# A change to a kernel

A Trainium2 kernel in Tile. Each change is traced through the code before it is run; then its result is given, and at the end why.

## The inputs

From the reference program:

~~~python
D_MODEL = 1024
BATCH = 1
SEQ = 1024
DEPTH = 1
N_META = 16
BLOCK = 128
WINDOW = 128
HEAD_DIM = 64
A_HEADS = D_MODEL // 256
A_V_DIM = 2 * HEAD_DIM
A_WIDTH = A_HEADS * A_V_DIM
B_HEADS = D_MODEL // 128
B_KV_HEADS = max(1, B_HEADS // 4)
B_GROUP = B_HEADS // B_KV_HEADS
B_WIDTH = B_HEADS * HEAD_DIM
D_FF = -(-8 * D_MODEL // (3 * 256)) * 256
EPS = 1e-6
QA_W = A_HEADS * 2 * HEAD_DIM
KA_W = A_HEADS * 2 * HEAD_DIM
VA_W = A_WIDTH
QB_W = B_WIDTH
KB_W = B_KV_HEADS * HEAD_DIM
VB_W = B_KV_HEADS * HEAD_DIM
GATE_W = D_MODEL
PROJ_W = QA_W + KA_W + VA_W + QB_W + KB_W + VB_W + 2 * GATE_W
kernel_name = "hybrid_diffattn_swa_gated_encoder"
_drawn_inputs = setup_inputs
def setup_inputs(seed: int = 0) -> dict:
    key = jax.random.key(seed)
    ks = jax.random.split(key, 20)
    def w(k, shape, fan_in):
        return jax.random.normal(k, shape, jnp.float32) * (fan_in ** -0.5)
    def gain(k, shape):
        return 1.0 + 0.02 * jax.random.normal(k, shape, jnp.float32)
    return {
        "x": jax.random.normal(ks[0], (BATCH, SEQ, D_MODEL), jnp.float32),
        "meta_tokens": jax.random.normal(ks[1], (N_META, D_MODEL), jnp.float32),
        "norm_mix": gain(ks[2], (DEPTH, D_MODEL)),
        "w_in": w(ks[3], (DEPTH, D_MODEL, PROJ_W), D_MODEL),
        "lambda_q1": 0.1 * jax.random.normal(ks[4], (DEPTH, HEAD_DIM), jnp.float32),
        "lambda_k1": 0.1 * jax.random.normal(ks[5], (DEPTH, HEAD_DIM), jnp.float32),
        "lambda_q2": 0.1 * jax.random.normal(ks[6], (DEPTH, HEAD_DIM), jnp.float32),
        "lambda_k2": 0.1 * jax.random.normal(ks[7], (DEPTH, HEAD_DIM), jnp.float32),
        "subln_gain": gain(ks[8], (DEPTH, A_V_DIM)),
        "sink_logits": 0.5 * jax.random.normal(ks[9], (DEPTH, B_HEADS), jnp.float32),
        "w_branch_a": w(ks[10], (DEPTH, A_WIDTH, D_MODEL), A_WIDTH),
        "w_branch_b": w(ks[11], (DEPTH, B_WIDTH, D_MODEL), B_WIDTH),
        "w_out": w(ks[12], (DEPTH, D_MODEL, D_MODEL), D_MODEL),
        "norm_ffn": gain(ks[13], (DEPTH, D_MODEL)),
        "w_ff_gate": w(ks[14], (DEPTH, D_MODEL, D_FF), D_MODEL),
        "w_ff_up": w(ks[15], (DEPTH, D_MODEL, D_FF), D_MODEL),
        "w_ff_down": w(ks[16], (DEPTH, D_FF, D_MODEL), D_FF),
        "norm_final": gain(ks[17], (D_MODEL,)),
    }
def setup_inputs(seed=0):
    import zlib
    import numpy as np
    out = dict(_drawn_inputs(seed))
    spreads = {}
    factors = {'norm_mix': 3.231,
     'lambda_k1': 3.904,
     'lambda_q2': 4.143,
     'subln_gain': 6.242,
     'sink_logits': 64.0,
     'norm_ffn': 3.974,
     'norm_final': 8.264}
    for name, (base, spread) in spreads.items():
        noise = np.random.default_rng([zlib.crc32(name.encode()), seed]).standard_normal(out[name].shape)
        drawn = base * np.exp(spread * noise) if base else spread * noise
        out[name] = __import__('jax').numpy.asarray(drawn.astype(out[name].dtype))
    for name, factor in factors.items():
        out[name] = (out[name] * factor).astype(out[name].dtype)
    return out
~~~

## The kernel

This version passes the check below. Parts that the changes do not touch are left out, as marked.

~~~python
from contextlib import ExitStack
from itertools import chain
import concourse.bass as bass
import concourse.tile as tile
from concourse import mybir
from concourse.masks import make_identity
from concourse._compat import with_exitstack
F32 = mybir.dt.float32
F32R = mybir.dt.float32r
BF16 = mybir.dt.bfloat16
I32 = mybir.dt.int32
AF = mybir.ActivationFunctionType
# ... lines 13 to 16 left out
P = 128
S = 1024
D = 1024
NM = 16
L = S + NM
DC = D // P
NT = S // P
HD = 64
AH = 4
BH = 8
BG = 2
FF = 2816
NF = FF // P
EPS = 1e-6
LAMBDA_INIT = 0.2
FAR = 1e32
SC = 5
N_WAIT = 3
PP2 = 2
COMBINE_POOL = (0, 1, 2, 3)
SLOTS = "sgsgsngsgsstntnt"
S_BUFS = (2, 2)
AT_BUFS = 2
G_BUFS = 2
GK_BUFS = 3
GR_BUFS = 5
# ... lines 43 to 49 stand in the diff
QK_BUFS = 3
W_BUFS = 2
X_BUFS = 2
T_LAG = 1
V_AT = 2
E_STEPS = 1
# ... lines 56 to 62 stand in the diff
NJ = NF // 2
SCHED = dict(schedule_with_timeline_sim=True)
C_QA, C_KA, C_VA, C_QB, C_KB, C_VB, C_GA, C_GB = 0, 512, 1024, 1536, 2048, 2176, 2304, 3328
@with_exitstack
def encoder_block(ctx: ExitStack, tc: tile.TileContext, x, meta, norm_mix, w_in, lq1, lk1, lq2, lk2,
                  subln, sink, w_ba, w_bb, w_o, norm_ffn, w_g, w_u, w_d, norm_final, out, dbg=None):
    nc = tc.nc
    x = x[0]
    out = out[0]
    w_in, w_ba, w_bb, w_o = w_in[0], w_ba[0], w_bb[0], w_o[0]
    w_g, w_u, w_d = w_g[0], w_u[0], w_d[0]
    def f32(ap):
        return ap.bitcast(F32)
    def pool(name, side="left", space=None, bufs=1):
        kw = {} if space is None else {"space": space}
        if space is not DRAM:
            kw["reuse_waits"] = "tile"
        cm = tc.tile_pool(name=name, bufs=bufs, side=side, **kw)
        p = cm.__enter__()
        return p, lambda: cm.__exit__(None, None, None)
# ... lines 83 to 85 left out
    def bank(p, tag, name, bufs):
        return p.tile([P, 512], F32, tag=tag, name=name, bufs=bufs)
    qa_d = [dram.tile([2, P, S], F32, name=f"qa_d{h}") for h in range(AH)]
    ka_d = [dram.tile([2, P, L], F32, name=f"ka_d{h}") for h in range(AH)]
    va_d = [dram.tile([P, 2, 9, P], F32, name=f"va_d{h}") for h in range(AH)]
    g_d = [dram.tile([P, S], F32, name=f"g_d{i}") for i in range(16)]
    ts_d = {p: dram.tile([P, 2, 4, 512], F32, name=f"ts_d{p}") for p in (5, 6, 7, 4)}
    ws_d = [dram.tile([P, 4, 4, P], F32, name=f"ws_d{k}") for k in range(8)]
    ya_d = [dram.tile([P, S], F32, name=f"ya_d{h}") for h in range(4)]
    yb_d = [dram.tile([2 * P, S], F32, name=f"yb_d{g}") for g in range(BG)]
# ... lines 96 to 101 left out
    def split(hi, lo, src, lo_eng):
        nc.scalar.activation(hi, src, AF.Copy)
        lo_eng.tensor_tensor(lo, src, f32(hi), ALU.subtract)
    def rstd_of(ss, n, parts, name):
        r = small.tile([P, 1], F32, tag="rstd", name=name)
        nc.gpsimd.tensor_scalar(r[:parts], ss, 1.0 / n, EPS, ALU.mult, ALU.add)
        nc.gpsimd.tensor_tensor(r[:parts], r[:parts], neg_half[:parts, 0:1], ALU.pow)
        return r
    def row(p, src, n, name):
        t = p.tile([P, n], F32, name=name, bufs=1)
        nc.sync.dma_start(t, src.broadcast_to([P, n]))
        return t
    def normed(p, src, parts, gain, name, tag="xn", bufs=2, on_pool=False):
        xn = p.tile([P, D], F32, tag=tag, name=f"xn_{name}", bufs=bufs)
        ss = small.tile([P, 1], F32, tag="ss", name=f"ss_{name}")
        nc.scalar.activation(xn[:parts], src, AF.Square, accum_out=ss[:parts])
        r = rstd_of(ss[:parts], D, parts, f"rstd_{name}")
        if on_pool:
            nc.gpsimd.tensor_scalar(xn[:parts], src, r[:parts], 1.0, ALU.mult, ALU.mult)
            nc.gpsimd.tensor_tensor(xn[:parts], xn[:parts], gain[:parts], ALU.mult)
        else:
            nc.vector.scalar_tensor_tensor(xn[:parts], src, r[:parts], gain[:parts], ALU.mult, ALU.mult)
        return xn
    def transposed(pp, xn, parts, hi, lo, at, name):
        for b in range(2):
            pt = pp(f"ptn_{name}_{b}").rearrange("p (c t) -> p c t", c=4)
            for c in range(4):
                k = 4 * b + c
                nc.tensor.transpose(pt[:, c, :parts], xn[:parts, k * P:(k + 1) * P], ident[:parts, :parts])
            h = hi[:, 4 * b:4 * b + 4, at:at + parts]
            nc.scalar.activation(h, pt[:, :, :parts], AF.Copy)
            nc.vector.tensor_tensor(lo[:, 4 * b:4 * b + 4, at:at + parts], pt[:, :, :parts], f32(h), ALU.subtract)
    acon, close_acon = pool("acon", "right")
    hpool, close_hpool = pool("hpool", "right")
    wpool, close_wpool = pool("wpool", "right")
    stage, close_stage = pool("stage", "right")
    psum2 = None
    psum1, close_psum1 = pool("psum1", space=PSUM)
    def pp_bank(name):
        return bank(psum1, "pp", name, 3 if psum1 is not psum2 else PP2)
    hT_hi = hpool.tile([P, DC, L], F32R, name="hT_hi")
    hT_lo = hpool.tile([P, DC, L], F32R, name="hT_lo")
# ... lines 144 to 149 left out
    def prep(col, name, p=None, lo_eng=None):
        w = wpool.tile([P, DC, P], F32, tag="w", name=f"w_{name}", bufs=2)
        if isinstance(col, tuple):
            for i, k in enumerate(col):
                nc.sync.dma_start(w[:, 4 * i:4 * i + 4], g_weights(k, 1, 0, P))
        else:
            nc.sync.dma_start(w, w_in[:, col:col + P].rearrange("(c p) n -> p c n", p=P))
        if p:
            both = p.tile([P, 2, DC, P], F32R, tag="k0", name=f"wb_{name}", bufs=1)
            wh, wl = both[:, 0], both[:, 1]
        else:
            wh = wpool.tile([P, DC, P], F32R, tag="wh", name=f"wh_{name}", bufs=W_BUFS)
            wl = wpool.tile([P, DC, P], F32R, tag="wl", name=f"wl_{name}", bufs=W_BUFS)
        split(wh, wl, w, lo_eng or nc.gpsimd)
        return wh, wl
# ... lines 165 to 173 left out
    def ensure(n):
        while order and len(prepped) < n:
            col = order.pop(0)
            prepped[col] = prep(col, f"c{col[0] if isinstance(col, tuple) else col}", lo_eng=nc.vector if col in on_vector else None)
    turning_v = []
    def project_steps(col, chunks, name, evac):
        wh, wl = prepped.pop(col)
        terms = [(wh, hT_hi), (wh, hT_lo), (wl, hT_hi)]
        for at, n in chunks:
            ps = pp_bank(f"pp_{name}_{at}")
            for c in range(DC):
                for i, (a, b) in enumerate(terms):
                    nc.tensor.matmul(ps[:, :n], a[:, c, :], b[:, c, at:at + n],
                                     start=(c == 0 and i == 0), stop=(c == DC - 1 and i == 2))
                if c == DC - 1:
                    evac(ps[:, :n], at, n)
                yield
    def project(col, chunks, name, evac):
        ensure(1)
        for i, _ in enumerate(project_steps(col, chunks, name, evac)):
            if i % DC == V_AT and turning_v:
                next(turning_v[0], None)
        ensure(W_BUFS - 1)
    def evac_split(scale, consume):
        def run(ps, at, n):
            st = stage.tile([P, 2, 512], F32R, tag="qk", name="qk_stage", bufs=QK_BUFS)
            hi, lo = st[:, 0, :n], st[:, 1, :n]
            if scale is None:
                nc.scalar.activation(hi, ps, AF.Copy)
                nc.vector.tensor_tensor(lo, ps, f32(hi), ALU.subtract)
            else:
                nc.scalar.activation(hi, ps, AF.Copy, scale=scale)
                nc.vector.scalar_tensor_tensor(lo, ps, scale, f32(hi), ALU.mult, ALU.subtract)
            consume(f32(st), at, n)
        return run
    def project_v(col, name, evac):
        vt = vtpool.tile([P, L + NM], F32, tag="vt", name=f"vt_{name}", bufs=1)
        project(col, K_CHUNKS, name, lambda ps, at, n: nc.scalar.copy(vt[:, at:at + n], ps))
        nc.vector.tensor_copy(vt[:, L:L + NM], vt[:, S:L])
        def turn():
            for b in range(3):
                nb = 4 if b < 2 else 1
                kp = P if b < 2 else 2 * NM
                pt = pp_bank(f"pv_{name}_{b}").rearrange("p (c t) -> p c t", c=4)
                for i in range(nb):
                    k = 4 * b + i
                    nc.tensor.transpose(pt[:kp, i, :], vt[:, k * P:k * P + kp], ident)
                evac(pt[:kp, :nb, :], 4 * b, nb, kp)
# ... lines 222 to 227 left out
    lowpool, close_low = pool("lowpool")
    for tag, size in (("k1", 2304), ("k0", 2080)):
        lowpool.tile([P, size], F32, tag=tag, name=f"{tag}_first", bufs=1)
    vtpool, close_vt = pool("vtpool")
    bpool, close_bpool = pool("bpool")
    kb = [(bpool if g else lowpool).tile([P, 2, NT, 144], F32R, tag=("k1", "kb")[g], name=f"kb{g}", bufs=1) for g in range(BG)]
# ... lines 234 to 238 left out
    def kb_consume(st, at, n):
        b0, nb = at // P, n // P
        for g in range(BG):
            rows = slice(64 * g, 64 * g + 64)
# ... lines 243 to 249 left out
    def vb_evac(pt, k0, nb, kp):
        for g in range(BG):
            src = pt[:, :, 64 * g:64 * g + 64]
# ... lines 253 to 272 left out
    def attend_b(g, t, qb):
        nm = f"{g}_{t}"
# ... lines 275 to 278 left out
        tb = tbx[:, j0:j0 + nb, :].rearrange("p j k -> p (j k)")
# ... lines 280 to 304 left out
        def finish():
            py = bank(psum1, "by", f"bpy_{nm}", 1)
            blocks = [(k, P, (k - b0) * 144) for k in range(b0, b1)] + [(8, P, (t - b0) * 144 + P)]
            for k, kp, o in blocks:
                pt = bank(psum1, "bt", f"bpt_{nm}_{k}", 2).rearrange("p (r t) -> p r t", r=4)
# ... lines 310 to 341 left out
        p, tag, bufs = (vtpool, "vt", 1) if i % 3 == 2 else (bpool, "bs", 2)
# ... lines 343 to 358 left out
    for _ in range(15):
# ... lines 360 to 371 left out
    for _ in range(7):
# ... lines 373 to 452 left out
    def token_sums(c):
        tt = nc.gpsimd.tensor_tensor
        def new(name):
            return tpool.tile([P, 512], F32, tag="ta", name=f"ta{name}_{c}", bufs=3)
        def part(hl, kh, half):
# ... lines 458 to 512 left out
    G_OUT = {2: (0, 0), 5: (1, 1), 3: (0, 1), 1: (0, 0), 6: (0, 1), 7: (1, 1), 4: (1, 0)}
# ... lines 514 to 519 left out
    def g_weights(k, kh, c0, cn):
        at = (C_GB, C_GA)[k // 4] + k % 4 * 256 + c0
        return w_in[kh * 512:kh * 512 + 512, at:at + cn].rearrange("(c p) n -> p c n", p=P)
    raw_s = {}
    def load_s(n):
        k, c = n // 2, n % 2 * 2
        raw = raw_s[n] = tpool.tile([P, 2, 2, 256], F32, tag="to", name=f"gw_{k}_{c}", bufs=2)
        for kh in range(2):
            nc.sync.dma_start(raw[:, kh], g_weights(k, kh, 0, 256)[:, c:c + 2])
    def weight_sums(n):
        k, c = n // 2, n % 2 * 2
        raw, tt = raw_s.pop(n), nc.gpsimd.tensor_tensor
        a11, a21, a12, a22 = (raw[:, i, :, j * P:j * P + P] for i in range(2) for j in range(2))
        out = [tpool.tile([P, 2, 2, P], F32, tag="ta", name=f"gs{j}_{k}_{c}", bufs=3) for j in range(2)]
        s1, s2, s3, s4 = (x[:, i] for x in out for i in range(2))
# ... lines 535 to 540 left out
    def g_place(p, k):
        row, half = G_OUT[p]
        return g_d[2 * k + row][:, half * 512:half * 512 + 512]
    def g_load(n, raw=None):
        p, k = order_g[n]
        if raw is None:
            raw = gpool.tile([P, 512], F32, tag="gr", name=f"gr{p}_{k}", bufs=GR_BUFS)
        raw = raw.rearrange("p (c n) -> p c n", n=P)
# ... lines 549 to 551 left out
    def g_split(n, op=None):
# ... lines 553 to 557 left out
        if p in (1, 6, 7):
            kept = g_kept[p, k] = gpool.tile([P, 512], F32, tag="gk", name=f"gk{p}_{k}", bufs=GK_BUFS)
# ... lines 560 to 624 left out
    for k in range(0, 6, 2):
        ensure(1)
        wh, wl = prepped.pop((k, k + 1))
# ... lines 628 to 669 left out
    gpool, close_gpool = pool("gpool", "right")
# ... lines 671 to 675 left out
    def load_w(raw, o, src):
        nc.sync.dma_start(raw.rearrange("p (c n) -> p c n", n=P), src[:, o * P:(o + 1) * P].rearrange("(c p) n -> p c n", p=P))
    def branch_w(p, o, src, nme, raw=None):
        if raw is None:
            raw = raw_tile(f"wbr{nme}_{o}")[:, 0:512]
            load_w(raw, o, src)
        w = raw.rearrange("p (c n) -> p c n", n=P)
        wh = p.tile([P, 2, 4, P], F32R, tag="wh", name=f"wbh{nme}_{o}", bufs=WB_BUFS)
        split(wh[:, 0], wh[:, 1], w, nc.vector if nme == "a" and o >= 4 else nc.gpsimd)
        return wh
    def branch_mm(ps, w, src, tk):
        for j in range(4):
            for n, (a, b) in enumerate(((0, 0), (0, 1), (1, 0))):
                nc.tensor.matmul(ps, w[:, a, j, :], src(j, b, tk),
                                 start=(j == 0 and n == 0), stop=(j == 3 and n == 2))
    def scores_a(h, t, ld, s):
        slope = 2.0 ** -(2 * (h + 1))
        qs, ks, _ = ld
        nm = f"{h}_{t}"
        mn = small.tile([P, 2, 4], F32, tag="amn", name=f"amn_{nm}")
        dn = small.tile([P, 2], F32, tag="adn", name=f"adn_{nm}")
        u0 = 896 - t * P
        for m in (1, 0):
            s[m] = s0s[t % 2] if m == 0 else apool2.tile([P, L], F32, tag="s1", name=f"as1_{nm}", bufs=S_BUFS[1])
            low = far_a
            for i, (k0, n) in enumerate(A_CHUNKS):
                ps = bank(psum2, "sc", f"aps_{nm}_{m}_{k0}", SC)
# ... lines 703 to 706 left out
                nc.vector.tensor_tensor_reduce(s[m][:, k0:k0 + n], ps[:, :n], far_by, slope, low,
                                               ALU.add, ALU.min, mn[:, m, i:i + 1])
# ... lines 709 to 717 left out
        nc.vector.scalar_tensor_tensor(s[0][:, 0:L], s[0][:, 0:L], dn[:, 0:1], s[1][:, 0:L], ALU.mult, ALU.add)
        nc.vector.tensor_copy(s[0][:, L:L + 2 * NM].rearrange("p (a k) -> p a k", a=2),
                              s[0][:, S:L].unsqueeze(1).broadcast_to([P, 2, NM]))
    def transpose_a(h, t, s, at_):
        i = t % 2
        for b in range(3):
            nb = 4 if b < 2 else 1
            kp = P
            pt = bank(psum2, "sc", f"apt_{h}_{t}_{b}", SC).rearrange("p (k t) -> p k t", k=4)
            for j in range(nb):
                k = 4 * b + j
                nc.tensor.transpose(pt[:kp, j, :], s[:, k * P:k * P + kp], ident)
            hi = at_[:kp, 4 * b:4 * b + nb, 0, i * P:(i + 1) * P]
            lo = at_[:, 4 * b:4 * b + nb, 1, i * P:(i + 1) * P] if b < 2 else hi[:NM]
            nc.scalar.activation(hi, pt[:kp, :nb], AF.Copy)
            nc.vector.tensor_tensor(lo, pt[:lo.shape[0], :nb], f32(hi)[:lo.shape[0]], ALU.subtract)
            yield
    def values_a(h, t, v, at_, py):
        cols = slice(t % 4 // 2 * 256, t % 4 // 2 * 256 + 256)
        for part in range(3):
            for k in range(3 * part, 3 * part + 3):
# ... lines 739 to 743 left out
    def normed_a(h, c, py):
        nm = f"{h}_{c}"
        ysq = apool2.tile([P, 512], F32, tag="ysq", name=f"ysq_{nm}", bufs=1)
        nc.scalar.activation(ysq, py, AF.Square)
        yg = apool2.tile([P, 512], F32, tag="yg", name=f"yg_{nm}", bufs=2)
        nc.scalar.activation(yg, py, AF.Copy, scale=gsub)
        yield
        pst = bank(psum2, "sc", f"apst_{nm}", SC)
        for i in range(4):
            nc.tensor.matmul(pst[:, i:i + 1], ysq[:, i * P:(i + 1) * P], ones, start=True, stop=True)
        f = small.tile([P, 4], F32, tag="af", name=f"af_{nm}", bufs=2)
        nc.vector.tensor_scalar(f, pst[:, 0:4], 1.0 / P, EPS, ALU.mult, ALU.add)
        nc.gpsimd.tensor_tensor(f, f, neg_half, ALU.pow)
        for _ in range(N_WAIT):
            yield
        pf = bank(psum2, "sc", f"apf_{nm}", SC)
        for i in range(4):
            nc.tensor.transpose(pf[:, i * P:(i + 1) * P], f[:, i:i + 1].broadcast_to([P, P]), ident)
# ... lines 762 to 773 left out
    def later(done):
        h, t, s, at_, v = done
        if t % 4 == 1:
            acc[0] = bank(psum2, "acc", f"apy_{h}_{t}", 1)
# ... lines 778 to 782 left out
    tiles, turning, tail = [], iter(()), []
    def step_tail():
        while tail and next(tail[0], True):
            tail.pop(0)
    for n in range(AH * NT + T_LAG):
        scoring, turning = iter(()), iter(())
        if n < AH * NT:
            h, t = divmod(n, NT)
# ... lines 791 to 794 left out
            if t % 2 == 0:
                at_ = apool3.tile([P, 9, 2, 256], F32R, tag="at", name=f"at{h}_{t}", bufs=AT_BUFS)
            s = [None, None]
            tiles.append((h, t, s, at_, ld[2]))
            scoring = scores_a(h, t, ld, s)
            if n == AH * NT - 1:
                yb_raw = [lowpool.tile([P, 2, S], F32, tag=f"k{m}", name=f"yb_raw{m}", bufs=1) for m in (1, 0)]
# ... lines 802 to 805 left out
        for what in SLOTS:
            if what == "s":
                next(scoring, None)
            elif what == "t":
                next(turning, None)
            elif what == "n":
# ... lines 812 to 814 left out
        for _ in scoring:
            pass
        if n == AH * NT - 1:
            for g in range(BG):
                nc.sync.dma_start(yb_raw[g], yb_d[g].rearrange("(j p) s -> p j s", p=P))
        for _ in turning:
            pass
        if n >= T_LAG and tiles[n - T_LAG][1] % 2:
            tail.append(later(tiles[n - T_LAG]))
    n_gates[0] += HOLD
    raw_w = []
    while tail:
        step_tail()
        fill(3)
        if g_done[0] == len(order_g) and not raw_w:
            raw_w += [gpool.tile([P, 512], F32, tag="gr", name=f"raw_w{o}", bufs=GR_BUFS) for o in range(2)]
            for o in range(2):
                load_w(raw_w[o], o, w_bb)
    order_pe.__exit__(None, None, None)
    close_apool3()
    close_apool2()
    close_apool()
# ... lines 837 to 843 stand in the diff
    close_psum2()
    close_gpool()
# ... lines 846 to 853 stand in the diff
    def op_tile(name):
# ... lines 855 to 866 stand in the diff
    for h in range(2):
        cols = slice(h * 512, h * 512 + 512)
        for j in range(4):
            split(yb_t[j][:, 0, cols], yb_t[j][:, 1, cols], yb_raw[j // 2][:, j % 2, cols], nc.vector)
    def yb(j, b, tk):
        return yb_t[j][:, b, tk]
    ya_t, raw_ya = {}, {}
    def load_ya(half):
        for i in range(2):
            raw_ya[half, i] = raw_tile(f"raw_ya{half}_{i}")
            for k in range(2):
                nc.sync.dma_start(raw_ya[half, i][:, k * 512:k * 512 + 512], ya_d[2 * i + k][:, half * 512:half * 512 + 512])
    def split_ya(half, j, p):
        ya_t[half, j] = p.tile([P, 2, 512], F32R, name=f"ya{half}_{j}")
        split(ya_t[half, j][:, 0], ya_t[half, j][:, 1], raw_ya[half, j // 2][:, j % 2 * 512:j % 2 * 512 + 512], nc.vector)
    def ya(j, b, tk):
        return ya_t[tk.start // 512, j][:, b]
    def gated(i, o, half, w, src):
        tk = slice(half * 512, half * 512 + 512)
        gt = ypool.tile([P, 512], F32, tag="gt", name=f"gt_{i}_{o}_{half}", bufs=GT_BUFS)
        nc.sync.dma_start(gt, g_d[8 * i + o][:, tk])
        nc.scalar.activation(gt, gt, AF.Sigmoid)
        ps = ps_bank(f"ppa_{o}_{half}_{i}")
        branch_mm(ps, w, src, tk)
        return gt, ps, tk
    order_pe = tc.manual_schedule(engines={mybir.EngineType.PE})
    order_pe.__enter__()
    for o in range(DC):
        w = first_w[o] if o < 2 else branch_w(ypool, o, w_bb, "b")
        for half in range(2):
# ... lines 897 to 944 stand in the diff
    first, rest, order_pm = (1, 2), (6, 5, 7, 3, 4), (1, 2, 6, 5, 7, 3, 4)
    N_EARLY = 3
    order_f = [(0, p, i) for p in first for i in range(2)]
    order_f += [(fp, p, i) for fp in range(1, N_EARLY) for i in range(2) for p in first]
    order_f += [(fp, p, i) for fp in range(N_EARLY) for p in rest for i in range(2)]
    order_f += [(fp, p, i) for fp in range(N_EARLY, NJ) for p in first + rest for i in range(2)]
    nf = len(order_f)
    steps = [("f", s) for s in order_f] + [("d", (p, j)) for p in order_pm for j in range(NJ)]
    a_d = {p: [dram.tile([P, 512], F32, name=f"aop_{p}_{j}") for j in range(NJ)] for p in order_pm}
    ops, prepared, used, loaded, freed = {}, [0], [0], [0], [0]
    def prepare(limit=OP_BUFS):
        while prepared[0] < len(steps):
            kind, s = steps[prepared[0]]
            need = 1 if kind == "f" else 2
            if used[0] + need > limit or (kind == "d" and prepared[0] >= nf + loaded[0]):
                break
            used[0] += need
            ops[kind, s] = weights(s[2], s[0], s[1]) if kind == "f" else ops_pm(*s)
            prepared[0] += 1
# ... lines 964 to 970 stand in the diff
            w = ahead.rearrange("p (c n) -> p c n", n=P)
            nc.sync.dma_start(w, src[:, fp * 256:fp * 256 + P].rearrange("(c p) n -> p c n", p=P))
            raws[i, fp, 0], raws[i, fp, 1] = w[:, 0:4], w[:, 4:8]
            return
        for kh in range(2):
            w = raw_tile(f"wf{i}_{fp}_{kh}").rearrange("p (c n) -> p c n", n=256)
            nc.sync.dma_start(w, src[kh * 512:kh * 512 + 512, fp * 256:fp * 256 + 256].rearrange("(c p) n -> p c n", p=P))
            raws[i, fp, kh] = w
    def weights(i, fp, p):
        if (p == 1 and fp) or (p == 6 and fp < N_EARLY):
            load_unit(i, fp, raw_tile(f"wf{i}_{fp}") if p == 1 and fp < N_EARLY else None)
        nm = f"{i}_{fp}_{p}"
        tt = nc.vector.tensor_tensor
        a11, a12 = (raws[i, fp, kh][:, :, 0:P] for kh in range(2))
# ... lines 985 to 991 stand in the diff
        elif p == 5:
            src = temps[i, fp]
        elif p == 3:
            tt(a12, a12, a11, ALU.subtract)
        op = op_tile(f"wop_{nm}").rearrange("p a (c n) -> p a c n", n=P)
        split(op[:, 0], op[:, 1], src, nc.gpsimd)
        return op
    wt, late, raws_d = {}, [], {}
    def load_d(p, j):
        ra = raws_d[p, j] = raw_tile(f"ra_{p}_{j}")
        def block(row, col, out):
            r = (2 * j + row) * P
            nc.sync.dma_start(out, w_d[r:r + P, col * 512:col * 512 + 512])
        nc.sync.dma_start(ra[:, 0:512], a_d[p][j])
        if p == 1:
            block(0, 0, ra[:, 512:])
            if wt:
                block(0, 1, wt["c"][:, j])
            else:
                missing.append(lambda: block(0, 1, wt["c"][:, j]))
        elif p == 2:
# ... lines 1013 to 1015 left out
    def ops_pm(p, j):
        nm = f"{p}_{j}"
        tt = nc.vector.tensor_tensor
        ra = raws_d.pop((p, j))
# ... lines 1020 to 1022 left out
        if p == 1:
            right = tmp
            later(lambda: tt(wt["a"][:, j], wt["c"][:, j], tmp, ALU.subtract))
        elif p == 2:
            right = wt["d"][:, j]
            later(lambda: tt(wt["e"][:, j], wt["b"][:, j], wt["a"][:, j], ALU.subtract))
        elif p == 6:
            right = wt["e"][:, j]
            later(lambda: tt(wt["d"][:, j], wt["d"][:, j], wt["e"][:, j], ALU.subtract))
        elif p == 5:
            right = wt["a"][:, j]
            later(lambda: tt(wt["c"][:, j], wt["b"][:, j], wt["c"][:, j], ALU.subtract))
        else:
            right = wt[{3: "b", 7: "c", 4: "d"}[p]][:, j]
        oa, ob = op_tile(f"oa_{nm}"), op_tile(f"ob_{nm}")
        split(oa[:, 0], oa[:, 1], left, nc.gpsimd if p in (7, 3, 4) else nc.vector)
        split(ob[:, 0], ob[:, 1], right, nc.vector)
        if p > 1:
            freed[0] += 1
        else:
            late.append(lambda: freed.__setitem__(0, freed[0] + 1))
        return oa, ob
    def four(t):
        return t.rearrange("p (c t) -> p c t", c=4)
    xns, sums_t, held = {}, {}, {}
    def norm_f(t):
        xn = raw_tile(f"xn_f{t}")
        ss = small.tile([P, 1], F32, tag="ss", name=f"ss_f{t}")
        nc.scalar.activation(xn, h2[t], AF.Square, accum_out=ss)
        r = rstd_of(ss, D, P, f"rstd_f{t}")
        nc.vector.scalar_tensor_tensor(xn, h2[t], r, gffn, ALU.mult, ALU.mult)
        nc.sync.dma_start(h2_d[t], h2[t])
        xns[t] = xn
    def turn_f(t):
        xn = xns.pop(t)
        half, u = divmod(t, 4)
        cols = slice(u * P, u * P + P)
# ... lines 1060 to 1066 stand in the diff
            pts.append(pt)
            if b or not half:
                op = b22 if half else (b11, b21)[b]
                nc.scalar.activation(op[:, 0, :, cols], pt, AF.Copy)
                nc.vector.tensor_tensor(op[:, 1, :, cols], pt, f32(op[:, 0, :, cols]), ALU.subtract)
            if not half:
                nc.scalar.copy(four(kept[:, b * 512:b * 512 + 512]), pt)
# ... lines 1074 to 1080 stand in the diff
        nc.vector.tensor_tensor(t2, pts[1], t1, ALU.subtract)
# ... lines 1082 to 1119 stand in the diff
            split(t_ops[p][:, 0, :, cols], t_ops[p][:, 1, :, cols], sums_t[u][p], nc.gpsimd if p == 4 else nc.vector)
    st = {}
    def product_f(fp, p, i):
        op, b = ops.pop(("f", (fp, p, i))), b_ops[p]
        u = st.setdefault((i, fp), {})
        nm = f"{i}_{fp}"
        which = {1: "b1", 6: "b1", 7: "b1", 4: "b1", 2: "b2", 5: "b3", 3: "b3"}[p]
        if p in (1, 2, 5):
            u[which] = ps_bank(f"pg_{nm}_{p}")
        ps = u[which]
        for c in range(4):
            for n, (x, y) in enumerate(((0, 0), (0, 1), (1, 0))):
                nc.tensor.matmul(ps, op[:, x, c, :], b[:, y, c, :], start=(p in (1, 2, 5) and c == 0 and n == 0),
                                 stop=(p in (4, 2, 3) and c == 3 and n == 2), skip_group_check=True)
        g = st.setdefault(("c", fp), {})
        def result(key, src, other=None):
            if i == 0:
                c = g[key] = c_tile(f"c_{nm}_{key}")
                if other is not None:
                    nc.vector.tensor_tensor(c, src, other, ALU.add)
                    src = c
                nc.scalar.activation(c, src, AF.Silu)
            else:
                if other is not None:
                    nc.vector.tensor_tensor(other, src, other, ALU.add)
                    src = other
                nc.vector.tensor_tensor(g[key], g[key], src, ALU.mult)
        if p in (1, 5):
            u[p] = p_tile(f"p{p}_{nm}")
            nc.scalar.copy(u[p], ps)
        elif p == 6:
            u[p] = p_tile(f"u2_{nm}")
            nc.scalar.copy(u[p], ps)
        elif p == 2:
            result("11", ps, u[1])
        elif p == 7:
            result("22", ps, u[5])
        elif p == 3:
            result("12", ps, u[6])
        else:
            result("21", ps)
            if i:
                a11, a21, a12, a22 = g["11"], g["12"], g["21"], g["22"]
                nc.sync.dma_start(a_d[1][fp], a11)
                s1, s2, s3, s4 = (c_tile(f"as{k}_{fp}") for k in range(1, 5))
                nc.vector.tensor_tensor(s1, a21, a22, ALU.add)
                nc.sync.dma_start(a_d[4][fp], a22)
                nc.vector.tensor_tensor(s3, a11, a21, ALU.subtract)
                nc.sync.dma_start(a_d[7][fp], s3)
                nc.vector.tensor_tensor(s2, s1, a11, ALU.subtract)
                nc.sync.dma_start(a_d[5][fp], s1)
                nc.sync.dma_start(a_d[6][fp], s2)
                nc.vector.tensor_tensor(s4, a12, s2, ALU.subtract)
                nc.sync.dma_start(a_d[2][fp], a12)
                nc.sync.dma_start(a_d[3][fp], s4)
    AFTER = {0: 5, 2: 6, 4: 7}
    for n in range(nf):
        prepare()
        if n in AFTER:
            turn_f(AFTER[n])
            if n == 0:
                split_t(0)
# ... lines 1182 to 1198 stand in the diff
    wt.update({n: wtpool.tile([P, NJ, 512], F32, name=f"wd_{n}") for n in "abcde"})
    upool, close_u = pool("upool")
    nfin = upool.tile([P, D], F32, name="nfin")
    order_all = tc.manual_schedule()
    order_all.__enter__()
    for load in missing:
        load()
    sums, sets = {}, {}
    BANKS = {1: 1, 6: 1, 7: 1, 4: 1, 2: 2, 5: 5, 3: 5}
    TARGET = {1: (0, 0), 2: (0, 0), 6: (0, 1), 3: (0, 1), 5: (1, 1), 7: (1, 1), 4: (1, 0)}
    LOADS = {2: (0, 0, 0), 6: (4, 0, 1), 5: (4, 1, 1), 3: (4, 1, 0)}
    def product_d(p, j, us_):
        oa, ob = ops["d", (p, j)]
        if BANKS[p] not in sets:
            sets[BANKS[p]] = [ps_bank(f"pd_{p}_{u}") for u in range(4)]
        ps = sets[BANKS[p]]
        for u in us_:
            for k, (a, b) in enumerate(((0, 0), (0, 1), (1, 0))):
                nc.tensor.matmul(ps[u], oa[:, a, u * P:(u + 1) * P], ob[:, b, :],
                                 start=(p in (1, 2, 5) and j == 0 and k == 0),
                                 stop=(p in (2, 3, 4) and j == NJ - 1 and k == 2), skip_group_check=True)
    def evict(p, u):
        half, col = TARGET[p]
        t, cols = 4 * half + u, slice(col * 512, col * 512 + 512)
        nc.vector.tensor_tensor(y[:, t, cols], y[:, t, cols], sets[BANKS[p]][u], ALU.add)
        yield
        if p in (2, 3, 7, 4):
            if t not in sums:
                sums[t] = upool.tile([P, 2], F32, name=f"ss_o{t}")
            sq = upool.tile([P, 512], F32, tag="sq", name=f"sq_{t}_{col}", bufs=2)
            nc.scalar.activation(sq, y[:, t, cols], AF.Square, accum_out=sums[t][:, col:col + 1])
# ... lines 1230 to 1233 left out
        if p == 7:
            nc.vector.tensor_tensor(y[:, t, cols], y[:, t, cols], nfin[:, cols], ALU.mult)
            nc.vector.tensor_scalar(sums[t][:, 1:2], sums[t][:, 1:2], D * EPS, None, ALU.add)
# ... lines 1237 to 1239 left out
        o = upool.tile([P, D], F32, tag="o", name=f"o_{t}", bufs=2)
        r = small.tile([P, 1], F32, tag="rstd", name=f"rstd_o{t}")
        nc.vector.tensor_tensor(r, ss[:, 0:1], ss[:, 1:2], ALU.add)
        nc.vector.tensor_scalar(r, r, 1.0 / D, EPS, ALU.mult, ALU.add)
        nc.gpsimd.tensor_tensor(r, r, neg_half[:, 0:1], ALU.pow)
        yield
        for i in range(2):
            at = slice(i * 512, i * 512 + 512)
            nc.vector.scalar_tensor_tensor(o[:, at], y[:, t, at], r, nfin[:, at], ALU.mult, ALU.mult)
        yield
        nc.sync.dma_start(out[t * P:(t + 1) * P, :], o)
    def finish_last(t):
        ss = sums[t]
        r = small.tile([P, 1], F32, tag="rstd", name=f"rstd_o{t}")
        nc.gpsimd.tensor_scalar(r, ss[:, 0:1], ss[:, 1:2], 1.0 / D, ALU.add, ALU.mult)
        nc.gpsimd.tensor_tensor(r, r, neg_half[:, 0:1], ALU.pow)
        yield
        o = upool.tile([P, D], F32, tag="o", name=f"o_{t}", bufs=2)
# ... lines 1258 to 1266 left out
    for n in range(nf, len(steps)):
        p, j = steps[n][1]
        while late and n >= nf + 3:
            late.pop(0)()
        prepare()
        if p in LOADS:
            at, half, col = LOADS[p]
            if at <= j < at + 4:
                t, cols = 4 * half + j - at, slice(col * 512, col * 512 + 512)
                nc.sync.dma_start(y[:, t, cols], h2_d[t][:, cols])
        if (p, j) == (7, 0):
            nc.sync.dma_start(nfin, norm_final.rearrange("(o n) -> o n", o=1).broadcast_to([P, D]))
        if p == 4 and j >= NJ - STAGGER:
            if j == NJ - 1:
                while running:
                    advance_all()
                for u in range(4):
# ... lines 1284 to 1289 left out
                    running.append(new)
# ... lines 1291 to 1296 left out
        if pending and j >= (5 if p == 2 else 1):
            running.append(evict(*pending.pop(0)))
# ... lines 1299 to 1305 left out
_INS = ['x', 'meta_tokens', 'norm_mix', 'w_in', 'lambda_q1', 'lambda_k1', 'lambda_q2', 'lambda_k2',
        'subln_gain', 'sink_logits', 'w_branch_a', 'w_branch_b', 'w_out', 'norm_ffn', 'w_ff_gate',
        'w_ff_up', 'w_ff_down', 'norm_final']
_OUTS = [((1, 1024, 1024), 'float32')]
def kernel(**inputs):
# ... lines 1311 to 1317 left out
    for name in _INS:
        a = _np.ascontiguousarray(inputs[name])
        arrays[f"in_{name}_dram"] = a
        args.append(nc.dram_tensor(f"in_{name}_dram", a.shape, _mybir.dt.from_np(a.dtype), kind="ExternalInput").ap())
    for i, (shape, dtype) in enumerate(_OUTS):
        dt = _mybir.dt.from_np(_np.dtype(dtype))
        args.append(nc.dram_tensor(f"out_{i}_dram", shape, dt, kind="ExternalOutput").ap())
# ... lines 1325 to 1329 left out
~~~

## The check

Each version is built for the chip and then run in the instruction-level simulator with its race detector on. The run must end, and the outputs must be finite and agree with the reference within bounds. A version can fail by a data race, a semaphore race, a deadlock, NaN or inf, wrong values, a read of memory that it has not written, or a refusal by the build. The simulator fills memory that was never written with NaN and refuses most reads of bytes that still belong to an earlier tile. Tile gives a tile its slot at its first write; tiles of one tag take their slots in the order in which the code first writes them, while other ready work may be reordered; a deadlock over slots is found when the kernel is built.

## Change 1, to the kernel above

~~~diff
--- before.py
+++ after.py
@@ -43,7 +43,7 @@
 GO_BUFS = 4
 HOLD = 30
 GT_BUFS = 4
-WB_BUFS = 5
+WB_BUFS = 4
 G_HEAD = 10
 G_FIRST = 4
 G_LAST = 4
@@ -56,7 +56,6 @@
 OP_BUFS = 8
 RING_RAW = 5
 PAD = 96
-P_BUFS = 7
 S_TMP = 2
 C_BUFS = 8
 STAGGER = 3
@@ -837,7 +836,7 @@
     close_vt()
     fill(1000)
     ypool, close_ypool = pool("ypool")
-    tb = [ypool.tile([P, 4, S], F32, name="tb"), *yb_raw]
+    tb = [ypool.tile([P, 4, S], F32, tag="tb", name="tb", bufs=1), *yb_raw]
     first_w = [branch_w(ypool, o, w_bb, "b", raw_w[o]) for o in range(2)]
     def tb_row(o, tk):
         return tb[0][:, o, tk] if o < 4 else tb[o // 2 - 1][:, o % 2, tk]
@@ -846,8 +845,12 @@
     close_hpool()
     close_acon()
     psum3, close_psum3 = pool("psum3", space=PSUM)
-    def ps_bank(name):
-        return bank(psum3, "bank", name, 8)
+    n_bank = [0]
+    def ps_bank(name, tag=None):
+        if tag is None:
+            tag = ("bankA", "bankB")[n_bank[0] % 2]
+            n_bank[0] += 1
+        return bank(psum3, tag, name, 4)
     pad, close_pad = pool("pad", "right")
     pad.tile([P, PAD // 4], F32, name="pad")
     ring, close_ring = pool("ring", "right")
@@ -855,12 +858,6 @@
         return ring.tile([P, 2, 512], F32R, tag="op", name=name, bufs=OP_BUFS)
     def raw_tile(name):
         return ring.tile([P, 1024], F32, tag="raw", name=name, bufs=RING_RAW)
-    wos = {}
-    def prep_wo(q, c):
-        w = raw_tile(f"wo_{q}_{c}")[:, 0:512]
-        nc.sync.dma_start(w, w_o[c * P:(c + 1) * P, q * 512:q * 512 + 512])
-        wos[q, c] = op_tile(f"woh_{q}_{c}")
-        split(wos[q, c][:, 0], wos[q, c][:, 1], w, nc.gpsimd)
     ya0pool, close_ya0 = pool("ya0pool")
     ybpool, close_yb = pool("ybpool")
     yb_t = [ybpool.tile([P, 2, S], F32R, name=f"yb{j}") for j in range(4)]
@@ -897,48 +894,107 @@
             gt, ps, tk = gated(0, o, half, w, yb)
             nc.vector.tensor_tensor(tb_row(o, tk), gt, ps, ALU.mult)
         if o in (1, 5):
-            load_ya(o // 4)
+            load_ya(1 - o // 4)
         if 2 <= o < 6:
-            split_ya(0, o - 2, ya0pool)
+            split_ya(1, o - 2, ya0pool)
     close_yb()
     yapool, close_ya = pool("yapool")
     for j in range(4):
-        split_ya(1, j, yapool)
-    mpool, close_mpool = pool("mpool", "right")
-    mT = mpool.tile([P, DC, 2, S], F32R, name="mT")
-    gffn = row(mpool, norm_ffn, D, "gffn")
-    first_f = [mpool.tile([P, 1024], F32, name=f"first_f{i}") for i in range(2)]
+        split_ya(0, j, yapool)
+    gpool2, close_gp = pool("gp", "right")
+    gp = gpool2.tile([P, 4096], F32, tag="gp", name="gp", bufs=1)
+    gffn = gp[:, 0:1024]
+    nc.sync.dma_start(gffn, norm_ffn.broadcast_to([P, D]))
+    s_f = [gp[:, 1024 + 512 * i:1536 + 512 * i] for i in range(4)]
+    first_f = [gp[:, 3072:4096], gp[:, 1024:2048]]
+    opool, close_ops = pool("ops", "right")
+    def half_op(p, tag, name):
+        return p.tile([P, 2, 4, 512], F32R, tag=tag, name=name, bufs=1)
+    OUT = (1, 5, 6, 3, 7, 2, 4)
+    m_ops = {1: half_op(opool, "oa", "mo1"), 5: half_op(opool, "ob", "mo5"), 3: half_op(opool, "oc", "mo3"), 6: half_op(opool, "od", "mo6")}
+    order_o = [(p, c) for p in OUT for c in range(4)]
+    wos, n_wo = {}, [0]
+    def wo_block(raw, at, row, col):
+        part = raw[:, at * 512:at * 512 + 512]
+        nc.sync.dma_start(part, w_o[row * P:row * P + P, col * 512:col * 512 + 512])
+        return part
+    def prep_wo():
+        if n_wo[0] == len(order_o):
+            return
+        p, c = order_o[n_wo[0]]
+        n_wo[0] += 1
+        tt = nc.vector.tensor_tensor
+        raw = raw_tile(f"wo_{p}_{c}")
+        if p in (1, 6):
+            src = wo_block(raw, 0, c, 0)
+        elif p in (3, 2):
+            src = wo_block(raw, 0, 4 + c, 0)
+        elif p == 5:
+            a, b = wo_block(raw, 0, c, 1), wo_block(raw, 1, 4 + c, 1)
+            src = s_f[c]
+            tt(src, a, b, ALU.add)
+        elif p == 7:
+            src, b = wo_block(raw, 0, c, 0), wo_block(raw, 1, c, 1)
+            tt(src, src, b, ALU.subtract)
+        else:
+            src = wo_block(raw, 0, 4 + c, 1)
+        if p == 6:
+            tt(s_f[c], s_f[c], src, ALU.subtract)
+            src = s_f[c]
+        elif p == 3:
+            tt(src, src, s_f[c], ALU.subtract)
+        wos[p, c] = op_tile(f"woh_{p}_{c}")
+        split(wos[p, c][:, 0], wos[p, c][:, 1], src, nc.gpsimd)
+    X, Y = slice(512, 1024), slice(0, 512)
+    def m_split(p, c, src):
+        split(m_ops[p][:, 0, c], m_ops[p][:, 1, c], src, nc.vector)
+    def m_sum(p, c):
+        tt = nc.vector.tensor_tensor
+        t, bx, b21 = tb_row(c, Y), tb_row(c, X), tb_row(4 + c, X)
+        if p == 5:
+            tt(t, t, bx, ALU.subtract)
+        elif p == 6:
+            tt(t, tb_row(4 + c, Y), t, ALU.subtract)
+        elif p == 7:
+            tt(bx, t, bx, ALU.subtract)
+            t = bx
+        else:
+            tt(b21, b21, t, ALU.subtract)
+            t = b21
+        m_split(p, c, t)
     ws_a = {}
-    order_a = [(o, h) for b in range(0, DC, 4) for h in range(2) for o in range(b, b + 4)]
+    order_a = [(o, half) for b, halves in ((0, (1, 0)), (4, (0, 1))) for half in halves for o in range(b, b + 4)]
     for n, (o, half) in enumerate(order_a):
         if o not in ws_a:
             ws_a[o] = branch_w(ypool, o, w_ba, "a")
+        if n == 12:
+            close_ya()
+            epool, close_e = pool("epool", "right")
+            m_ops[2] = half_op(epool, "oe", "mo2")
         gt, ps, tk = gated(1, o, half, ws_a[o], ya)
         nc.vector.tensor_tensor(gt, gt, ps, ALU.mult)
-        nc.gpsimd.tensor_tensor(gt, gt, tb_row(o, tk), ALU.add)
-        split(mT[:, o, 0, tk], mT[:, o, 1, tk], gt, nc.vector)
+        nc.gpsimd.tensor_tensor(tb_row(o, tk), tb_row(o, tk), gt, ALU.add)
+        if n // 4 == 1:
+            m_sum(5, o)
+        else:
+            m_split((1, None, 3, 2)[n // 4], o % 4, tb_row(o, tk))
         if n >= 8:
-            prep_wo(0, n - 8)
-    close_ya()
+            prep_wo()
     close_ya0()
-    close_ypool()
-    close_low()
-    bops, close_bops = pool("bops")
     h2pool, close_h2 = pool("h2pool")
-    def half_op(p, name):
-        return p.tile([P, 2, 4, 512], F32R, name=name)
     def h2_tile(name):
-        return h2pool.tile([P, D], F32, tag="h2", name=name, bufs=NT)
-    b11, b21, b22 = (half_op(bops, n) for n in ("b11", "b21", "b22"))
-    h2 = []
-    for t in range(NT):
-        h2.append(h2_tile(f"h2_{t}"))
+        return h2pool.tile([P, D], F32, tag="h2", name=name, bufs=4)
+    def wide_tile(name):
+        return ypool.tile([P, D], F32, tag="wh", name=name, bufs=WB_BUFS)
+    h2 = {}
+    for t in (4, 5, 6, 7, 0, 1, 2, 3):
+        h2[t] = (wide_tile if t >= 4 else h2_tile)(f"h2_{t}")
         nc.sync.dma_start(h2[t], x[t * P:(t + 1) * P, :])
     h2_d = [dram.tile([P, D], F32, name=f"h2_d{t}") for t in range(NT)]
-    def out_mm(ps, t, q, c):
+    def out_mm(ps, p, u, c):
         for n, (a, b) in enumerate(((0, 0), (0, 1), (1, 0))):
-            nc.tensor.matmul(ps, mT[:, c, a, t * P:(t + 1) * P], wos[q, c][:, b],
-                             start=(c == 0 and n == 0), stop=(c == DC - 1 and n == 2))
+            nc.tensor.matmul(ps, m_ops[p][:, a, c, u * P:(u + 1) * P], wos[p, c][:, b], start=(p in (1, 5, 2) and c == 0 and n == 0),
+                             stop=(p in (3, 2, 4) and c == 3 and n == 2), skip_group_check=True)
     def out_add(ps, t, q):
         cols = slice(q * 512, q * 512 + 512)
         nc.vector.tensor_tensor(h2[t][:, cols], h2[t][:, cols], ps, ALU.add)
@@ -964,7 +1020,7 @@
         while prepared[0] >= nf and loaded[0] < min(len(steps) - nf, freed[0] + RING_RAW):
             load_d(*steps[nf + loaded[0]][1])
             loaded[0] += 1
-    raws, temps, spools = {}, {}, []
+    raws, temps = {}, {}
     def load_unit(i, fp, ahead=None):
         src = (w_g, w_u)[i]
         if ahead is not None:
@@ -985,7 +1041,7 @@
         a21, a22 = (raws[i, fp, kh][:, :, P:256] for kh in range(2)) if p not in first else (None, None)
         src = {1: a11, 2: a12, 6: a11, 7: a21, 3: a12, 4: a22}.get(p)
         if p == 6:
-            s1 = temps[i, fp] = spools[0].tile([P, 4, P], F32, tag="s", name=f"s1_{nm}", bufs=S_TMP)
+            s1 = temps[i, fp] = ypool.tile([P, 4, P], F32, tag="wh", name=f"s1_{nm}", bufs=WB_BUFS)
             tt(s1, a21, a22, ALU.add)
             tt(a21, a11, a21, ALU.subtract)
             tt(a11, s1, a11, ALU.subtract)
@@ -1060,7 +1116,7 @@
         pts = []
         kept = None if half else h2_tile(f"kept_{u}")
         for b in range(2):
-            pt = four(ps_bank(f"ptn_f{t}_{b}"))
+            pt = four(ps_bank(f"ptn_f{t}_{b}", "bankA"))
             for c in range(4):
                 k = 4 * b + c
                 nc.tensor.transpose(pt[:, c, :], xn[:, k * P:(k + 1) * P], ident)
@@ -1074,7 +1130,7 @@
         if not half:
             held[u] = kept
             return
-        kept, more = held.pop(u), h2_tile(f"ts_{u}")
+        kept, more = held.pop(u), wide_tile(f"ts_{u}")
         left, low = four(kept[:, 0:512]), four(kept[:, 512:])
         t1, t2 = four(more[:, 0:512]), four(more[:, 512:])
         nc.vector.tensor_tensor(t1, pts[0], left, ALU.subtract)
@@ -1082,38 +1138,68 @@
         nc.vector.tensor_tensor(left, t2, left, ALU.subtract)
         nc.vector.tensor_tensor(low, low, t2, ALU.subtract)
         sums_t[u] = {5: t1, 6: t2, 7: left, 4: low}
-    for i in range(2):
-        load_unit(i, 0, first_f[i])
-    for q, g in ((0, 0), (0, 1), (1, 0)):
-        pss = [ps_bank(f"po_{q}_{t}") for t in range(4 * g, 4 * g + 4)]
-        for c in range(DC):
-            for i in range(4):
-                out_mm(pss[i], 4 * g + i, q, c)
-            if (q, g) == (0, 1):
-                prep_wo(1, c)
-        for i in range(4):
-            out_add(pss[i], 4 * g + i, q)
-            if q:
-                norm_f(i)
-    for t in range(4, NT):
-        ps = ps_bank(f"po_1_{t}")
-        for c in range(DC):
-            out_mm(ps, t, 1, c)
-        out_add(ps, t, 1)
-        norm_f(t)
-        for k in {4: (0,), 5: (1, 2), 6: (3, 4), 7: ()}[t]:
+    xb = [ps_bank(f"po_x{u}", "bankB") for u in range(4)]
+    yb_ = [ps_bank(f"po_y{u}", "bankA") for u in range(4)]
+    for p in (1, 5, 6, 3, 7):
+        pss = yb_ if p in (5, 3) else xb
+        for c in range(4):
+            for u in range(4):
+                out_mm(pss[u], p, u, c)
+            prep_wo()
+            if p == 1:
+                m_sum(6, c)
+        for u in range(4):
+            if p == 1:
+                out_add(xb[u], 4 + u, 0)
+            elif p == 5:
+                out_add(yb_[u], u, 1)
+            elif p == 6:
+                out_add(xb[u], u, 0)
+            elif p == 3:
+                out_add(yb_[u], u, 0)
+            else:
+                out_add(xb[u], u, 1)
+                norm_f(u)
+        if p == 1:
+            m_ops[7] = half_op(opool, "oa", "mo7")
+            for c in range(4):
+                m_sum(7, c)
+        elif p == 5:
+            m_ops[4] = half_op(opool, "ob", "mo4")
+            for c in range(4):
+                m_sum(4, c)
+        elif p == 6:
+            b21 = half_op(opool, "od", "b21")
+        elif p == 3:
+            b11 = half_op(opool, "oc", "b11")
+            for i in range(2):
+                load_unit(i, 0, first_f[i])
+    b22 = half_op(opool, "oa", "b22")
+    def second(p, u):
+        ps = ps_bank(f"po_z{u}", "bankA") if p == 2 else xb[u]
+        for c in range(4):
+            out_mm(ps, p, u, c)
+        out_add(ps, 4 + u, 0 if p == 2 else 1)
+        if p == 4:
+            norm_f(4 + u)
+    for p, u, k in ((2, 0, None), (2, 1, None), (2, 2, 0), (2, 3, None), (4, 0, 1), (4, 1, 2), (4, 2, 3), (4, 3, 4)):
+        second(p, u)
+        if k is not None:
             turn_f(k)
     prepare(2 * 2)
-    close_mpool()
-    topool, close_topool = pool("topool", "right")
-    t_ops = {p: half_op(topool, f"t_{p}") for p in (5, 6, 7, 4)}
+    t_ops = {5: half_op(opool, "ob", "t_5"), 6: half_op(epool, "oe", "t_6"), 7: half_op(ypool, "tb", "t_7"), 4: half_op(gpool2, "gp", "t_4")}
     b_ops = {1: b11, 2: b21, 3: b22, **t_ops}
-    pcopy, close_pcopy = pool("pcopy", "right")
     cpools = []
+    n_copy, copies = [0], [None]
     def p_tile(name):
-        return pcopy.tile([P, 512], F32, tag="pc", name=name, bufs=P_BUFS)
+        i = n_copy[0] % 4
+        if i == 0:
+            m = n_copy[0] // 4 % 2
+            copies[0] = lowpool.tile([P, 4, 512], F32, tag=f"k{m}", name=f"copies_{name}", bufs=1)
+        n_copy[0] += 1
+        return copies[0][:, i]
     def c_tile(name):
-        return cpools[0].tile([P, 512], F32, tag="c", name=name, bufs=C_BUFS) if cpools else p_tile(name)
+        return cpools[0].tile([P, 512], F32, tag="c", name=name, bufs=C_BUFS) if cpools else ypool.tile([P, 512], F32, tag="gt", name=name, bufs=GT_BUFS)
     def split_t(u):
         cols = slice(u * P, u * P + P)
         for p in (6, 5, 7, 4):
@@ -1182,17 +1268,16 @@
             split_t(AFTER[n] - 4)
             if AFTER[n] == NT - 1:
                 close_h2()
-                sp, close_spool = pool("spool")
-                spools.append(sp)
                 cp, close_cpool = pool("cpool")
                 cpools.append(cp)
         product_f(*steps[n][1])
         used[0] -= 1
     close_cpool()
-    close_spool()
-    close_pcopy()
-    close_topool()
-    close_bops()
+    close_ypool()
+    close_low()
+    close_e()
+    close_ops()
+    close_gp()
     ypool, close_y = pool("ypool2")
     y = ypool.tile([P, NT, D], F32, name="y")
     wtpool, close_wt = pool("wtpool")
~~~

### Trace

1. Hunks in order.
- Constants: `WB_BUFS` 5 to 4; `P_BUFS` removed.
- `tb` gets tag "tb", one buffer.
- `ps_bank`: one tag of 8 banks becomes "bankA" and "bankB" of 4 each, alternating through `n_bank`, or named by the caller.
- `wos`/`prep_wo` removed here and redefined later.
- `load_ya`/`split_ya` halves swapped.
- `mpool` replaced by `gp` (gain, `s_f`, `first_f`) and `opool` ("oa" to "od"); new `order_o`, `m_split`, `m_sum`.
- `order_a` starts with half 1; `epool` opens at n == 12; `tb_row` now receives the gated sum.
- `h2`: four tiles in `h2pool`, four in tag "wh".
- `s1` moves from `spool` to tag "wh"; `ts_` uses `wide_tile`; `ptn_f` names bankA.
- The output projection becomes seven products over `xb` (bankB), `yb_` and `po_z` (bankA).
- `t_ops` reuse "ob", "oe", "tb", "gp"; product copies go to the `lowpool` tags "k0"/"k1"; early `c_tile` uses "gt".
- Closing order adjusted.

2. Is the seven-product algebra right? Let A11, A12 be tokens 512 to 1023 with feature rows 0 to 3 and 4 to 7, and A21, A22 tokens 0 to 511. The left operands are p1 A11, p5 A21-A11, p6 S = A22-A21+A11, p3 A22, p7 S-A11 = A22-A21, p2 A12, p4 A12-S. The right operands are p1 W11, p5 W12+W22, p6 T = W12+W22-W11, p3 W21-T, p7 W11-W12, p2 W21, p4 W22.
- Rows 4+u, column 0: p1+p2 = A11W11+A12W21.
- Rows u, column 0: (p1+p6)+(p5+p3) = A21W11+A22W21.
- Rows u, column 1: p5+(p1+p6+p7) = A21W12+A22W22.
- Rows 4+u, column 1: p1+p6+p7+p4 = A11W12+A12W22.
All four match the `out_add` targets.

3. Are the in-place sums taken in a safe order? `m_sum(5)` overwrites tb(c,Y) from the original A11; `m_sum(6)` makes it S; `m_sum(7)` overwrites tb(c,X) after p1's operand was split; `m_sum(4)` reads S and the untouched A12. `out_mm` sets start for p1, p5 and p2 at c == 0 only, one bank per u, so no open group's bits are cleared by another; the Trainium skill's PSUM page makes that a per-bank clear. Closed.

4. Weight operands: `order_o` has 28 entries. Steps n = 8..15 prepare p1 and p5, filling the 8 "op" slots. In product p1, c = 0, the matmuls on `wos[1,0]` precede `prep_wo()` for p6, so one slot frees each time. At p7, c, there are 3-c of p7, 4 of p2 and c of p4 live, 7 in all, and one is added. 8+20 = 28 calls. `first_f[1] = gp[:, 1024:2048]` overlaps `s_f[0]` and `s_f[1]`, but it loads after p3, when p3's reads of `s_f` (made in p5's loop) have been written in code. Closed.

5. Space at the widest point, printed pools only, KiB. After: lowpool 17.1, ypool 16+16+8 = 40, ya0 and ya 32, pad 0.1, ring 32+20 = 52, gp 16, ops 64; total 221.2. Before: 17.1, ypool 16+20+8 = 44, 32, 0.1, 52, mpool 64+4+8 = 76; also 221.2. With `epool` (16) the ya pool (16) is gone; `h2pool` (16) replaces ya0 (16); `cpool` (16) follows `close_h2`. No growth over the passing peak.

6. Tag "wh": `h2[4..7]` take four slots and are last used in `norm_f(4..7)`. `ts_0..3` follow, and are read by `split_t(u)` by n = 4. The first `s1` belongs to step 12, (0, 6, 0); `prepare` at n = 0 reaches step 7 with 8 ops, so step 12 is prepared at n = 5. It closes.

7. Product copies: group 0 holds p1 of fp 0 and fp 1; group 1 holds p1 of fp 2 and p6 of fp 0; group 2 begins with p5 of fp 0, after group 0's readers (p2 of fp 0 and fp 1). A group takes 8192 bytes against k0's 8320. Closes.

8. PSUM tags in the projection: `xb` holds all of bankB until p4. The others, `yb_`, `po_z`, `ptn_f`, all name bankA. `yb_` is last read after p3, before the first `po_z`. Closes.

9. PSUM tags in `product_f`: does alternation give each tag at most four live tiles? Untagged calls before this are 16 in the first gated loop and 16 in the second, an even count, so the next is bankA. The line is `if p in (1, 2, 5): u[which] = ps_bank(f"pg_{nm}_{p}")`. The order from `order_f`, whose `for i in range(2) for p in first` applies to fp 1 and 2:
- step 0: p1 i0 fp0, A; step 1: p1 i1 fp0, B
- step 2: p2 i0, A; step 3: p2 i1, B
- step 4: p1 i0 fp1, A; step 5: p2, B; step 6: p1 i1 fp1, A; step 7: p2, B
- step 8: p1 i0 fp2, A; step 9: p2, B; step 10: p1 i1 fp2, A; step 11: p2, B

The p2 banks are short-lived. The p1 bank is "b1", which p6, p7 and p4 accumulate into, so it lives until p4 of that (i, fp). Every p4 stands in the `rest` part, from step 20 on.

10. At step 10, bankA's live tiles are those of steps 0, 4, 6 and 8, which is all four slots; step 10 needs a fifth. BankB holds just one long-lived tile, step 1's. In the old form one tag of 8 held the six b1 tiles and two others. If the parity at the start were odd, the same five tiles would share bankB, and the tagged `ptn_f` calls do not advance `n_bank`, so parity gives no escape.

11. Could reordering free step 0's bank before step 10? Its last use is (0, 4, 0), step 20. That accumulation must follow p7's read in `result("22", ps, u[5])`, which needs `u[5]` from p5 of fp 0, step 14. Step 14 takes the next untagged bank, n_bank index 12 from here, which is bankA again. Tiles of one tag are first written in code order, so step 14 waits for step 10, step 10 for a slot, and the earliest candidate slot for p4, which waits for step 14. The banks of steps 4, 6 and 8 are released by still later p4s, whose own p5 tiles come later too. The cycle holds on any order, whether or not the PE's order is fixed here.

12. Remaining places, briefly. `t_4` in "gp" is allocated after `prepare(2 * 2)`, which consumes p1 and p2 of fp 0, the only readers of `first_f`; `gffn` is last read in `norm_f(7)`. `t_7` in "tb" follows the last `m_sum`. Early `c_tile` in "gt" is called once, at n = 2, before `cpool` exists. New elementwise operands are SBUF for GpSimd, and VectorE takes one PSUM input at most.

13. Weighing: the algebra, space and other slot reuses close. The alternating tags leave five long-lived b1 accumulators on one four-bank tag, on every schedule. The slot wait can never be met, and such a cycle is found when the kernel is built. The forecast is a deadlock over PSUM slots at the p1 product of fp 2, i 1.

Verdict before the run: it deadlocks (chance of passing: 4 in 100).

### Result

The version deadlocked.

~~~text
DeadlockException: Deadlock detected!
Tile pg_1_2_1_9160 (needed by I-9161, InstMatmult from kernel.py::1218) is waiting for a slot of tag 'bankA' of pool 'psum3' (bufs=4); all of that tag's slots are held by pg_0_0_1_8906, pg_0_1_1_9036, pg_0_2_1_9123, pg_1_1_1_9088.
Tile wop_0_0_3_9175 (needed by I-9176, InstActivation from kernel.py::102) is waiting for a slot of tag 'op' of pool 'ring' (bufs=8); all of that tag's slots are held by wop_0_0_5_9102, wop_0_0_6_9058, wop_0_0_7_9138, wop_1_0_5_9120, wop_1_0_6_9085, wop_1_0_7_9157, wop_1_2_1_8986, wop_1_2_2_9004.
Tile wf1_1_1_9271 (needed by I-9272, InstDMACopy from kernel.py::1033) is waiting for a slot of tag 'raw' of pool 'ring' (bufs=5); all of that tag's slots are held by wf0_0_1_9052, wf0_1_0_9244, wf0_1_1_9246, wf1_0_1_9079, wf1_1_0_9269.
If the tiles on a line above must be live at the same time, raise bufs= for their tag or give some of them another tag.
  line 1410, in kernel: with _tile.TileContext(nc, **SCHED) as tc:
~~~

## Trying a fix

Steps 9 and 10 found it: `pg_1_2_1` is step 10's fifth `bankA` tile; `pg_0_0_1`, `pg_0_1_1`, `pg_1_1_1` and `pg_0_2_1` hold all four slots. The `op` and `raw` lines follow from that stall. A repair must put three long-lived tiles on each tag; choosing by `i` does so.

~~~diff
--- before.py
+++ after.py
@@ -1212,5 +1212,5 @@
         which = {1: "b1", 6: "b1", 7: "b1", 4: "b1", 2: "b2", 5: "b3", 3: "b3"}[p]
         if p in (1, 2, 5):
-            u[which] = ps_bank(f"pg_{nm}_{p}")
+            u[which] = ps_bank(f"pg_{nm}_{p}", ("bankA", "bankB")[i])
         ps = u[which]
         for c in range(4):
~~~

Each tag then holds at most three b1 tiles, one per early fp, plus one p2 or p5 tile: four. The `ptn_f` pairs at n = 0, 2 and 4 meet at most two product tiles on bankA, one of them short-lived. `product_d` still alternates, two per tag in each set of four. The remaining risk is a race or wrong value in the new reuses, hidden until now because the build stopped; the counts and algebra favour a pass. Chance of passing: 86 in 100.

The patched version passed the check.

The run confirms that choosing the tag by `i` removes the stall and that nothing it hid fails this check; the patched version was not run on a chip. The patch cures the fault, giving up only the alternation in `product_f`. "must put three long-lived tiles on each tag" is false: four on one tag, and two with the short tiles on the other, also fit the count.

## Why change 1 failed

A tag's slots serve only that tag, so eight banks split into two tags of four do not pool: each tag's own long-lived tiles have to fit, with a slot over where short-lived ones share it. First writes in code order keep a later tile from passing the waiting one. The slot rule comes from the stated check and the counts from the code. Before the change, any free bank of the one tag of eight could serve any call.

On a chip. The build stops while the instructions are being ordered, so no program exists and nothing reaches a chip.

The trace in hindsight. The forecast was right, and by the real cause; steps 9 and 10 decided it, and they hold. Recounted: 32 untagged calls before the products, p4 from step 20 of `order_f`, step 14 at index 12 and so bankA, 28 weight operands, 221.2 KiB both before and after, 8192 bytes against 8320, and one early `c_tile` call at n = 2.

The message shows one schedule only, so it does not settle step 11's claim that no reordering frees a slot; that claim rests on the code. Step 11 also leaves a gap there. The p5 bank that goes with step 6's tile (i 1, fp 1) has index 15 on step 11's count of `n_bank` and falls on bankB, so bankA's order alone does not hold step 6's bank. Its p4 result also reads `g["21"]`, which i 0's p4 of fp 1 writes, and that p4 waits for a p5 tile on bankA after step 10, so the conclusion stands.

The algebra and in-place sums closed in steps 2 and 3, and the slot reuse after the stall, could not be tested by the failing build. Those lines stand unchanged in the patched version, which passed with them. Step 5 sums printed pools only.

To carry over. When the slots of one tag are split over several tags, write out the tag of every tile in code order and count the tiles that must be live at once on each tag. A regular pattern of long and short tiles can put all the long ones on one side.
